# A change to a kernel

A Trainium2 kernel in raw Bass. Each change is traced through the code before it is run; then its result is given, and at the end why.

## The inputs

From the reference program:

~~~python
D_MODEL = 1024
BATCH = 1
SEQ = 512
DEPTH = 1
DEC_BATCH = 1
DEC_SEQ = 2048
PAST_LEN = 128
D_PLE = 256
RW_HEADS = 8
RW_HEAD_DIM = 64
RW_WIDTH = RW_HEADS * RW_HEAD_DIM
W_LORA = 64
A_LORA = 64
RW_CONV_COLS = 3 * RW_WIDTH + 2 * W_LORA + A_LORA
DA_HEADS = 4
DA_QK_DIM = 64
DA_V_DIM = 2 * DA_QK_DIM
DA_WIDTH = DA_HEADS * DA_V_DIM
MIX_WIDTH = RW_WIDTH + DA_WIDTH
IN_COLS = RW_CONV_COLS + RW_WIDTH + 4 * DA_WIDTH
CONV_WIDTH = 3
Q_BLOCK = 128
NORM_EPS = 1e-6
LN_X_EPS = 64e-5
KK_EPS = 1e-12
ALIBI_MAX_BIAS = 8.0
kernel_name = 'hybrid_rwkv7_diffattn_encoder'
_drawn_inputs = setup_inputs
def setup_inputs(seed: int = 0) -> dict:
    key = jax.random.key(seed)
    ks = jax.random.split(key, 32)
    f32 = jnp.float32
    def nrm(k, shape, s):
        return s * jax.random.normal(k, shape, f32)
    return {
        'x_prompt': nrm(ks[0], (BATCH, SEQ, D_MODEL), 1.0),
        'x_sample': nrm(ks[1], (DEC_BATCH, DEC_SEQ, D_MODEL), 1.0),
        'p_prompt': nrm(ks[2], (DEPTH, BATCH, SEQ, D_PLE), 1.0),
        'p_sample': nrm(ks[3], (DEPTH, DEC_BATCH, DEC_SEQ, D_PLE), 1.0),
        'norm_pre': 1.0 + nrm(ks[4], (DEPTH, D_MODEL), 0.05),
        'w_in': nrm(ks[5], (DEPTH, D_MODEL, IN_COLS), D_MODEL ** -0.5),
        'w_out': nrm(ks[6], (DEPTH, MIX_WIDTH, D_MODEL), MIX_WIDTH ** -0.5),
        'rw_conv_w': jnp.array([0.25, 1.0, 0.25], f32)[None, :, None]
                     + nrm(ks[7], (DEPTH, CONV_WIDTH, RW_CONV_COLS), 0.05),
        'rw_conv_b': nrm(ks[8], (DEPTH, RW_CONV_COLS), 0.01),
        'rw_w0': nrm(ks[9], (DEPTH, 2, RW_WIDTH), 1.0) - 0.5,
        'rw_w_up': nrm(ks[10], (DEPTH, 2, W_LORA, RW_WIDTH), 0.5 * W_LORA ** -0.5),
        'rw_a0': nrm(ks[11], (DEPTH, RW_WIDTH), 0.1),
        'rw_a_up': nrm(ks[12], (DEPTH, A_LORA, RW_WIDTH), 0.5 * A_LORA ** -0.5),
        'rw_k_k': 0.85 + nrm(ks[13], (DEPTH, RW_WIDTH), 0.05),
        'rw_k_a': 1.0 + nrm(ks[14], (DEPTH, RW_WIDTH), 0.05),
        'rw_r_k': nrm(ks[15], (DEPTH, RW_HEADS, RW_HEAD_DIM), 0.1),
        'rw_ln_g': 1.0 + nrm(ks[16], (DEPTH, RW_WIDTH), 0.05),
        'rw_ln_b': nrm(ks[17], (DEPTH, RW_WIDTH), 0.01),
        'da_q_norm': 1.0 + nrm(ks[18], (DEPTH, 2, DA_QK_DIM), 0.05),
        'da_k_norm': 1.0 + nrm(ks[19], (DEPTH, 2, DA_QK_DIM), 0.05),
        'da_lambda': nrm(ks[20], (DEPTH, 4, DA_QK_DIM), 0.1),
        'da_subln': 1.0 + nrm(ks[21], (DEPTH, DA_V_DIM), 0.05),
        'ple_proj': nrm(ks[22], (DEPTH, D_PLE, D_MODEL), D_PLE ** -0.5),
        'ple_norm': 1.0 + nrm(ks[23], (DEPTH, D_MODEL), 0.05),
        'ple_gate_w': nrm(ks[24], (DEPTH, D_MODEL, D_MODEL), D_MODEL ** -0.5),
        'ple_gate_b': nrm(ks[25], (DEPTH, D_MODEL), 0.01),
    }
def setup_inputs(seed=0):
    import zlib
    import numpy as np
    out = dict(_drawn_inputs(seed))
    spreads = {}
    factors = {'rw_conv_b': 8.0,
     'rw_a0': 3.01,
     'rw_k_k': 43.654,
     'rw_ln_g': 3.323,
     'rw_ln_b': 35.426,
     'da_q_norm': 4.342,
     'da_k_norm': 4.274,
     'da_subln': 4.184,
     'ple_norm': 2.705,
     'ple_gate_b': 35.044}
    for name, (base, spread) in spreads.items():
        noise = np.random.default_rng([zlib.crc32(name.encode()), seed]).standard_normal(out[name].shape)
        drawn = base * np.exp(spread * noise) if base else spread * noise
        out[name] = __import__('jax').numpy.asarray(drawn.astype(out[name].dtype))
    for name, factor in factors.items():
        out[name] = (out[name] * factor).astype(out[name].dtype)
    return out
~~~

## The kernel

This version passes the check below. Parts that the changes do not touch are left out, as marked.

~~~python
import concourse.bass as bass
from concourse import mybir
from contextlib import ExitStack
F32 = mybir.dt.float32
ALU = mybir.AluOpType
ACT = mybir.ActivationFunctionType
AX = mybir.AxisListType
D_MODEL = 1024
D_PLE = 256
RW_HEADS, RW_DIM = 8, 64
RW_WIDTH = RW_HEADS * RW_DIM
LORA = 64
# ... lines 13 to 16 left out
P = 128
# ... lines 18 to 33 left out
    def sb(self, name, shape):
        return self.ctx.enter_context(self.nc.sbuf_tensor(f"{self.name}_{name}", shape, F32))
# ... lines 36 to 49 left out
PK_AR, PK_BK, PK_V, PK_RKK, PK_END = 0, 512, 1024, 1152, 1280
A_SLOT, R_SLOT = (0, 1), (1, 0)
# ... lines 52 to 64 left out
    for at, v in ((T_A0, a0[0]), (T_KK, k_k[0]), (T_KA, k_a[0])):
# ... lines 66 to 68 left out
def conv_phase(nc, pack_room, corner_room, w, x_pair, qk_first, u_room, early, tokens, sequences, x_d, norm_pre, w_in, ident_d, uT_d, packs, ablk, w_up, a_up, vectors, table, full):
# ... lines 70 to 72 left out
    G = RW_WIDTH // P
# ... lines 74 to 77 left out
    with Phase(nc, "cv") as ph:
# ... lines 79 to 89 left out
        ident = ph.sb("ident", [P, P])
# ... lines 91 to 108 left out
        pk = pack_room[:, :].rearrange("p (q n) -> p q n", q=NQ)
# ... lines 110 to 128 left out
        R, V = 0, 1
# ... lines 130 to 152 left out
        def turned(c):
            return 2 * c + 2 + (E if c else 0)
# ... lines 155 to 235 left out
            def setup(ins):
                nonlocal n
                n += 1
                ins.then_inc(s["setup"], 1)
                pool.wait_ge(s["setup"], n)
# ... lines 241 to 269 left out
        def _(act):
# ... lines 271 to 323 left out
            def decays(k):
# ... lines 325 to 330 left out
                at = (k % G) * NB * NQ + (k // G) * NQ + 1
# ... lines 332 to 397 left out
        def _(dve):
# ... lines 399 to 409 left out
            def x_evict(c, grp):
# ... lines 411 to 418 left out
                ins = nc.vector.tensor_tensor(uT[b % 2][:, 4 * grp:4 * grp + 4, 1 + t * P:1 + t * P + P], turns[:, :].rearrange("p (k t) -> p k t", k=4),
# ... lines 420 to 540 left out
        def _(pe):
# ... lines 542 to 598 left out
            def sums(k):
                pe.wait_ge(s["sq_ready"], k + 1)
                if k:
                    pe.wait_ge(s["root_ready"], k)
                else:
                    pe.wait_ge(s["table_ready"], 1)
                pe.wait_ge(s["xt_evac"], 2 * min(k + 5, NT))
                nc.tensor.matmul(stb[:, :], block_ones[:, :], sq[:, :], start=True, stop=True).then_inc(s["ss_ready"], 1)
            def corners(k):
# ... lines 608 to 612 left out
                own = pk_of(k)
                if k:
                    pe.wait_ge(s["am_evac"], 2 * k)
                for d in range(2):
                    a_at, b_at = PK_AR + 256 * d + P * A_SLOT[d], PK_BK + 256 * d
                    rows_at, cols_at = (b_at, a_at) if d == 0 else (a_at, b_at)
                    for q in range(NQ):
                        for i in range(2):
                            for h in range(2):
                                hs = slice(64 * h, 64 * h + 64)
                                at = 64 * (NQ * d + q)
# ... lines 624 to 689 left out
def rest_phase(nc, following, room, w_in_place, first_u, qk, u_room, early, late, tokens, uT_d, w_in, q_gain, k_gain, ident_d, q_kT, v_tok, gates, ablk, tblk, nblk):
    NT = tokens // P
    NJ = NT // 4
    G = RW_WIDTH // P
    B = 64
    SHORT = 9
    with Phase(nc, "rs") as ph:
        tok_out = [ph.sb(f"tok_out{i}", [P, 3, 512]) for i in range(2)]
        qk_out = [ph.sb(f"qk_out{i}", [P, 2, 4, P]) for i in range(2)]
        tt = [ph.sb("tt0", [P, B, B]), room[:, :].rearrange("p (j t) -> p j t", j=B)]
# ... lines 700 to 704 left out
        ident = ph.sb("ident", [P, P])
# ... lines 706 to 711 left out
        tr = ph.banks("tr", 2)
# ... lines 713 to 723 left out
        t_v, n_v = (t.rearrange("(b u) (d l) e -> d b u l e", u=4 * G, d=2) for t in (tblk, nblk))
# ... lines 725 to 813 left out
        def _(act):
            def turned(t):
                if t == 0:
                    act.wait_ge(s["gains_ready"], 4)
                act.wait_ge(s["tr_ready"], 2 * t + 1)
                if t >= 2:
                    act.wait_ge(s[f"qk_stored{t % 2}"], 32 * (t // 2))
                for h in range(DA_HEADS):
                    nc.scalar.activation(qk_out[t % 2][:, 0, h, :], tr[0][:, h * P:h * P + P], ACT.Identity, scale=gains[:, h:h + 1]).then_inc(s["tr_evac"], 1)
                act.wait_ge(s["tr_ready"], 2 * t + 2)
                nc.scalar.activation(qk_out[t % 2][:, 1, :, :].rearrange("p h t -> p (h t)"), tr[1][:, :], ACT.Identity, scale=gains[:, 4:5]).then_inc(s["tr_evac"], 1)
# ... lines 825 to 891 left out
        def _(dve):
            st = Steps(dve, s["step"], 0)
            def solve(i):
                for j, k in pieces[i] if i < len(pieces) else []:
# ... lines 896 to 915 left out
                    else:
                        last.then_inc(s["solved"], 1)
                        dve.wait_ge(s["solved"], j + 1)
# ... lines 919 to 925 left out
            for t in range(NT):
# ... lines 927 to 929 left out
                if t == 0:
                    dve.wait_ge(s["const"], 96)
# ... lines 932 to 939 left out
        def _(pe):
            def turn(t):
                pe.wait_ge(s["qkn"], 16 * t + 16)
                for i in range(2):
                    if t:
                        pe.wait_ge(s["tr_evac"], 5 * t - (1 - i))
                    for h in range(4):
                        last = nc.tensor.transpose(tr[i][:, h * P:(h + 1) * P], qk[t % 2][:, (4 * i + h) * P:(4 * i + h + 1) * P], ident[:, :])
                    last.then_inc(s["tr_ready"], 1)
            for n, (t, u) in enumerate(order):
                b, half = t // 2, slice(t % 2 * P, t % 2 * P + P)
                if t % 2 == 0 and b and u == 0:
                    pe.wait_ge(s[f"u_in{b % 2}"], 16 * (b // 2) + 16 * (b % 2))
                w, at = (w_in_place, 512 * u) if u < 3 else (w_gates, 512 * (u - 3))
# ... lines 954 to 963 left out
                for k in range(KC):
                    last = nc.tensor.matmul(tm[n % 6][:, :], uT[b % 2][:, k, half], w[:, k, at:at + 512], start=(k == 0), stop=(k == KC - 1))
                last.then_inc(s["tm_ready"], 1)
                if u == (2 if t == NT - 1 else 4) and t:
                    if t == 1:
# ... lines 969 to 974 stand in the diff
        self.room = pack_room
        self.pk = [pack_room[:, PK_END * i:PK_END * i + PK_END] for i in range(2)]
        self.lanes = pack_room[:, 2 * PK_END:2 * PK_END + 3 * 512]
        self.tt = [self.lanes[:, 512 * i:512 * i + 512].rearrange("p (u c) -> p u c", u=4) for i in range(3)]
        self.carry_in = self.lanes[:, 1024:1536].rearrange("p (d n) -> p d n", d=2)
        self.mask = mask_room[:, 0:896].rearrange("p (d n) -> p d n", d=2)
        self.ident = mask_room[:, 896:1024]
        self.s = {n: nc.alloc_semaphore(f"un_{n}") for n in ("in0", "in1", "in2", "st0", "st1", "st2", "ident", "masked", "zeroed")}
        self.carried = nc.alloc_semaphore("ch_carry0")
        self.blocks = packs.shape[0] // 16
        self.t_v, self.n_v = (t.rearrange("n (u i) (s t) -> n i s u t", i=2, t=64) for t in (tblk, nblk))
    def lane(self, n):
        g, b, q = n // (4 * self.blocks), n // 4 % self.blocks, n % 4
        return 16 * b + 4 * g + q
    def masks(self, pool):
        n = 0
        def step(ins):
            nonlocal n
            n += 1
            ins.then_inc(self.s["masked"], 1)
            pool.wait_ge(self.s["masked"], n)
        step(self.nc.gpsimd.memset(self.mask[:, :, :], 1.0))
        for d in range(2):
            sign = 1 if d == 0 else -1
            for at, compare in (((0, 128)[d], ALU.is_gt), ((128, 0)[d], ALU.is_ge), ((320, 256)[d], ALU.is_ge)):
                step(self.nc.gpsimd.affine_select(out=self.mask[:, d, at:at + P], in_=self.mask[:, d, at:at + P], compare_op=compare,
                                                  fill=0.0, base=0, pattern=[[sign, P]], channel_multiplier=-sign))
    def load_ident(self, sp):
        sp.dma_start(self.ident, self.ident_d).then_inc(self.s["ident"], 16)
    def load_pack(self, sp, n, pk):
        sp.dma_start(pk, self.packs[n]).then_inc(self.s[f"in{n % 3}"], 16)
    def load_solved(self, sp, n):
        for i in range(2):
            r = slice(64 * i, 64 * i + 64)
            sp.dma_start(self.tt[n % 3][r, :, 64 * i:64 * i + 64], self.t_v[self.lane(n)][i]).then_inc(self.s[f"st{n % 3}"], 16)
def unit_phase(nc, ahead, sequences, tokens, packs, tblk, nblk, carry, local, kept, ident_d, full, idle, late):
    G = RW_WIDTH // P
    NCH = tokens // P
    NI = G * NCH
    with Phase(nc, "un") as ph:
        ident, mask, tt = ahead.ident, ahead.mask, ahead.tt
# ... lines 1016 to 1042 stand in the diff
        s.update(late)
        ph.sems.extend(late.values())
        last_solved = 4 * (NCH // 4 - 1)
        def rest_stored(engine):
            engine.wait_ge(s["stored"], 64 * (NCH // 4))
            for i in range(2):
                engine.wait_ge(s[f"tok_stored{i}"], 48 * (NCH // 2))
                engine.wait_ge(s[f"qk_stored{i}"], 32 * (NCH // 2))
        SU_AK, SU_RK, SU_OFF, SU_RB = (0, 128), (128, 0), (256, 384), (320, 256)
        turns = range(-2, NI + 1)
        def real(n):
            return 0 <= n < NI
        def carry_at(n, rows, d, first, last):
# ... lines 1056 to 1061 stand in the diff
        def _(sp):
            def load_corners(n):
# ... lines 1064 to 1076 stand in the diff
                sp.wait_ge(s["own_evac"], n * 2 + 2)
# ... lines 1078 to 1084 stand in the diff
            for n in range(NI):
                if n + 4 < NI:
# ... lines 1087 to 1099 stand in the diff
                sp.dma_start(ahead.carry_in[:, d, :], carry.rearrange("c p d n -> c d p n")[first[d]][d]).then_inc(ahead.carried, 16)
            store(NI - 1)
            for i in range(3):
                sp.wait_ge(s[f"local{i}"], 16 * len(range(i, NI, 3)))
        @block.gpsimd
        def _(pool):
            n = 0
            def setup(ins):
                nonlocal n
                n += 1
                ins.then_inc(s["setup"], 1)
                pool.wait_ge(s["setup"], n)
# ... lines 1112 to 1122 stand in the diff
                pool.wait_ge(s[f"in{n % 3}"], n // 3 * 16 + 16)
                pool.wait_ge(s["fp_ready"], n * 2 + 2)
                for d in range(2):
                    r_at = PK_AR + 256 * d + P * R_SLOT[d]
                    nc.gpsimd.tensor_tensor(a[:, d, P:P + 64], ident2[:, :], f[:, d:d + 1].broadcast_to([P, 64]),
                                            ALU.mult).then_inc(s["ad_ready"], 1)
                    nc.gpsimd.tensor_scalar(a[:, d, 0:P], pk[n % 3][:, r_at:r_at + P], f[:, d:d + 1], None,
                                            ALU.mult).then_inc(s["ad_ready"], 1)
        @block.scalar
        def _(act):
            def own(n, h):
                hs, ys = halves(h)
                act.wait_ge(s["carry_evac"], n * 4 + 2 * h + 2)
                if n == NCH and h == 0:
                    rest_stored(act)
                nc.scalar.copy(carry_at(n, hs, slice(0, 2), 192, 256), ob[h][hs, 384:512].rearrange("p (d c) -> p d c", d=2)).then_inc(s["own_evac"], 1)
# ... lines 1139 to 1173 stand in the diff
            for h in range(2):
                act.dma_start(ident2[64 * h:64 * h + 64, :], ident_d[0:64, 0:64]).then_inc(s["const"], 16)
            first_corners(2)
            ahead.load_solved(act, 2)
            for n in turns:
# ... lines 1179 to 1219 stand in the diff
                    if n == NCH:
                        rest_stored(dve)
# ... lines 1222 to 1276 stand in the diff
                    off = ar + 64 if d == 0 else ar
                    b_at = PK_BK + 256 * d
                    for h in range(2):
                        hs, ys = halves(h)
                        mm(sc[d][h][:, 256:448], p_[hs, b_at:b_at + P], p_[hs, off:off + 192], start=True, stop=True)
                    for h in range(2):
                        hs, ys = halves(h)
                        mm(sc[d][h][:, 0:256], p_[hs, b_at + P:b_at + 256], p_[hs, ar:ar + 256], start=True, stop=True).then_inc(s["sc_ready"], 1)
# ... lines 1285 to 1322 stand in the diff
                pe.wait_ge(s["wz_evac"], n + 1)
# ... lines 1324 to 1365 stand in the diff
    NCH = tokens // P
    with Phase(nc, "ch") as ph:
        cb = [units.carry_in] + [units.room[:, 512 * i:512 * i + 512].rearrange("p (d n) -> p d n", d=2) for i in range(3)]
        H = [units.room[:, 1536 + 512 * i:2048 + 512 * i].rearrange("p (u c) -> p u c", c=64) for i in range(2)]
        ysum = ph.sb("ysum", [P, NCH, G * P])
        hb = ph.banks("hb", 2)
        yb = ph.banks("yb", 4)
        s = {n: ph.sem(n) for n in ("carry1", "carry2", "carry3", "h_ready", "h_evac", "y_ready", "y_evac", "first_stored", "ident")}
        s["carry0"] = units.carried
        ph.sems.append(units.carried)
        loaded = [ph.sem(f"local{c}") for c in range(NCH)]
        block = ph.ctx.enter_context(nc.Block())
        carry_v = carry.rearrange("c p d n -> c d p n")
        local_v = local.rearrange("(g c) p k n -> c k p g n", g=G)
        steps = [(i, first, t, (t, 2 * first + count - 1 - t), t - first >= count // 2)
                 for i, (first, count) in enumerate(sequences) for t in range(first, first + count)]
# ... lines 1382 to 1386 left out
        def _(sp):
            for i, first, t, chunk, last in steps:
                if t >= 4:
                    sp.wait_ge(s["y_evac"], 2 * t - 6)
                for d in range(2 if t else 0):
                    sp.dma_start(cb[t % 4][:, d, :], carry_v[chunk[d]][d]).then_inc(s[f"carry{t % 4}"], 16)
            sp.dma_start(ident[:, :], ident_d).then_inc(s["ident"], 16)
            for part in range(4):
                following.load(sp, part)
            sp.wait_ge(s["ident"], 16)
# ... lines 1397 to 1400 left out
        def _(act):
            def local_in(step):
                i, first, t, chunk, last = step
# ... lines 1404 to 1408 left out
            for i, first, t, chunk, last in steps:
# ... lines 1410 to 1412 left out
                if last:
                    act.wait_ge(s["y_evac"], 2 * t + 2)
# ... lines 1415 to 1418 left out
        def _(dve):
            for part in range(8):
                following.distances(dve, part)
            for i, first, t, chunk, last in steps:
# ... lines 1423 to 1429 left out
                for d in range(2):
                    ins = nc.vector.tensor_tensor(new[:, G * d + 1:G * d + G, :], update[:, G * d + 1:G * d + G, :],
# ... lines 1432 to 1439 left out
                    nc.vector.tensor_tensor(ysum[:, c, :], yb[2 * (t % 2) + d][:, :], ysum[:, c, :], ALU.add).then_inc(s["y_evac"], 1)
        @block.tensor
        def _(pe):
            for i, first, t, chunk, last in steps:
# ... lines 1444 to 1447 left out
                for d, g, h in units:
                    hs, u = slice(64 * h, 64 * h + 64), G * d + g
# ... lines 1450 to 1453 left out
                for d, g, h in units:
                    hs, ys = slice(64 * h, 64 * h + 64), slice(64 - 64 * h, 128 - 64 * h)
                    ins = nc.tensor.matmul(yb[2 * (t % 2) + d][ys, P * g:P * g + P], old[hs, G * d + g, :], carry_at(t, chunk, hs, d, g, 0, P), start=True, stop=True)
                ins.then_inc(s["y_ready"], 1)
class Ahead:
    def __init__(self, nc, ctx, name, first, count, q_kT, v_tok, last=False, spare=None):
        t0, S, HD = first * P, count * P, DA_HEADS
        self.nc, self.S = nc, S
        def room(n, used, least):
            return ctx.enter_context(nc.sbuf_tensor(f"{name}_{n}", [P, max(used, least) if last else used], F32))
        self.k_room, self.v_room = room("kT", HD * S, KC * D_MODEL), room("v", count * DA_WIDTH, KC * D_MODEL)
        self.q0_room, self.wide_room = room("qz0", HD * P, 0), room("wide", 2 * S - P, 3584)
# ... lines 1466 to 1489 left out
class OutputAhead:
    def __init__(self, nc, ctx, idle, last, spare, y, o_tok, local, gates, rows, w_out):
        G = RW_WIDTH // P
        self.nc, self.last, self.G = nc, last, G
# ... lines 1494 to 1496 left out
        self.st = ctx.enter_context(nc.sbuf_tensor("fn_st", [P, 4, 24], F32))
# ... lines 1498 to 1505 left out
        self.bonus, self.ln_g, self.ln_b, self.subln = [ctx.enter_context(nc.sbuf_tensor(f"fn_{n}", shape, F32)) for n, shape in (
# ... lines 1507 to 1556 left out
    def vector_part(self, dve, steps, part, turned, all_turned):
        s, st = self.s, self.st
        tt, ts, reduce = self.nc.vector.tensor_tensor, self.nc.vector.tensor_scalar, self.nc.vector.tensor_reduce
# ... lines 1560 to 1569 left out
        ys, os_ = per_head(y, 64), per_head(o, P)
# ... lines 1571 to 1625 left out
def attention_phase(nc, name, first, count, q_kT, o_tok, lam_d, ident, here, following, output):
    S = count * P
    W = min(S, 1024)
    NG = S // W
    PIECES = W // 512
    GP = 2 * NG * PIECES
    R = max(1, S // 1024)
    BR = count // R
# ... lines 1634 to 1637 left out
    with Phase(nc, name) as ph:
# ... lines 1639 to 1717 left out
        def _(act):
# ... lines 1719 to 1723 left out
            def turned(g, r):
                if g >= 2 and r == 0:
                    act.wait_ge(s["pv_ready"], g - 1)
                act.wait_ge(s["tp_ready"], R * g + r + 1)
                for i, half in enumerate((lower, upper)):
                    nc.scalar.copy(attT[g % 2][:, BR * r:BR * r + BR, half],
                                   tb[i][:, 0:64 * BR].rearrange("p (c q) -> p c q", q=64)).then_inc(s["tp_evac"], 1)
# ... lines 1731 to 1756 left out
        def _(dve):
            first_steps = Steps(dve, output.s["first_step"], 0) if output else None
            def reduce(g, k):
# ... lines 1760 to 1770 left out
                for i in range(PIECES):
                    at, last = k * W + 512 * i, k == NG - 1 and i == PIECES - 1
# ... lines 1773 to 1792 left out
            def joined(g):
                dve.wait_ge(s["pv_ready"], g + 1)
                if g >= 2:
                    dve.wait_ge(s["o_done"], g - 1)
                nc.vector.tensor_scalar(o2[:, g % 2, :], pb[1][:, 0:P], ri[:, g % HD, 0:1], None, ALU.mult).then_inc(s["half_evac"], 1)
# ... lines 1798 to 1829 left out
        def _(pe):
            def scores(g, k):
                n, h = g // HD, g % HD
                if k == 0:
                    if h == 0:
                        pe.wait_ge(s[f"q{n % 2}"], 16 * (n // 2) + 16)
                    if n == 0:
                        pe.wait_ge(s[f"k{h}"], 16)
                for c in range(W // 512):
                    at = k * W + c * 512
                    for m, rows in enumerate((lower, upper)):
                        if k:
                            pe.wait_ge(s["red"], reduced(g, 0, c, m))
                        elif g:
                            pe.wait_ge(s["red"], reduced(g - 1, NG - 1, c, m))
                        nc.tensor.matmul(gb[m][:, c * 512:(c + 1) * 512], qz[n % 2][rows, h, :], kT[rows, h, at:at + 512], start=True, stop=True).then_inc(s["sc_ready"], 1)
            def turn(g, r):
# ... lines 1847 to 1852 left out
                for c in range(BR):
                    at = (BR * r + c) * P
# ... lines 1855 to 1895 left out
def output_phase(nc, tokens, x_d, p_d, y, local, gates, o_tok, h_d, out_d, w_out, ple_proj, gate_w, rows, ident, here):
    G = RW_WIDTH // P
    NP = tokens // (2 * P)
    HALF = D_MODEL // 2
    Q = KC // 2
# ... lines 1901 to 1904 left out
    with Phase(nc, "fn") as ph:
        wo, wg, wt, yy, st, pT, ejunk = here.wo, here.wg, here.wt, here.yy, here.st, here.pT, here.ejunk
        wp = ph.sb("wp", [P, 2, D_MODEL])
        yb, o, gt, bonus = here.yb, here.o, here.gt, here.bonus
# ... lines 1909 to 1917 left out
        tr = ph.banks("tr", 2)
# ... lines 1919 to 2339 left out
    NI = G * (tokens // P)
# ... lines 2341 to 2351 left out
    local = scratch("local", (NI, P, 2, P))
# ... lines 2353 to 2371 left out
        ident = ctx.enter_context(nc.sbuf_tensor("ident", [P, P], F32))
        ahead = Ahead(nc, ctx, "at0", *sequences[0], q_kT, v_tok)
# ... lines 2374 to 2402 left out
~~~

## The check

Each version is built for the chip and then run in the instruction-level simulator with its race detector on. The run must end, and the outputs must be finite and agree with the reference within bounds. A version can fail by a data race, a semaphore race, a deadlock, NaN or inf, wrong values, a read of memory that it has not written, or a refusal by the build. The simulator fills memory that was never written with NaN and refuses most reads of bytes that still belong to an earlier tile.

## Change 1, to the kernel above

~~~diff
--- before.py
+++ after.py
@@ -969,6 +969,9 @@
                         pe.wait_ge(s["const"], 96)
                     turn(t - 1)
             turn(NT - 1)
+TK_V, TK_A, TK_BK, TK_BONUS, TK_ONE = 0, 64, 192, 448, 450
+TK_X = TK_ONE
+TK_HEAD, TK_END = (0, TK_X + 256), 2 * TK_ONE + 256
 class UnitAhead:
     def __init__(self, nc, pack_room, mask_room, packs, tblk, nblk, ident_d):
         self.nc, self.packs, self.ident_d = nc, packs, ident_d
@@ -1016,27 +1019,24 @@
         ident2 = ph.sb("ident2", [P, 64])
         pair = ph.sb("pair", [P, 2])
         pk = [*ahead.pk, ph.sb("pk2", [P, PK_END])]
-        tf = [ph.sb(f"tf{i}", [P, 2, 64]) for i in range(3)]
+        tf = [t.rearrange("p (d h c) -> p d h c", d=2, h=2) for t in (idle.q0_room[:, 0:256], idle.q0_room[:, 256:512], ph.sb("tf2", [P, 256])[:, :])]
         su = [ph.sb(f"su{i}", [P, 2, 2, 448])[:, :, :, :] for i in range(2)] + [idle.k_room[:, 0:1792].rearrange("p (d h n) -> p d h n", d=2, h=2)]
-        vz = [ph.sb(f"vz{i}", [P, P])[:, :] for i in range(2)] + [idle.v_room[:, 512:640]]
-        bk_tok = [ph.sb(f"bk_tok{i}", [P, 2, 2, P])[:, :, :, :] for i in range(2)] + [idle.v_room[:, 0:512].rearrange("p (k d c) -> p k d c", k=2, d=2)]
-        ax = [ph.sb(f"ax{i}", [P, 2, 2, P]) for i in range(2)]
-        xf = [ph.sb(f"xf{i}", [P, 2, 64]) for i in range(2)]
+        tk = [ph.sb(f"tk{i}", [P, TK_END])[:, :] for i in range(2)] + [idle.v_room[:, 0:TK_END]]
+        xf = [idle.v_room[:, 1552 + 128 * i:1680 + 128 * i].rearrange("p (h c) -> p h c", h=2) for i in range(2)]
         wz = [ph.sb(f"wz{i}", [P, 2, 2, P]) for i in range(2)]
-        fp = [idle.v_room[:, 640 + 2 * i:642 + 2 * i] for i in range(3)]
-        bn = [idle.v_room[:, 648 + 2 * i:650 + 2 * i] for i in range(3)]
-        ad = [ph.sb(f"ad{i}", [P, 2, 192])[:, :, :] for i in range(2)] + [idle.v_room[:, 656:1040].rearrange("p (d n) -> p d n", d=2)]
+        fp = [idle.v_room[:, 1160 + 2 * i:1162 + 2 * i] for i in range(3)]
+        ad = [ph.sb(f"ad{i}", [P, 2, 192])[:, :, :] for i in range(2)] + [idle.v_room[:, 1168:1552].rearrange("p (d n) -> p d n", d=2)]
         carry_out = [ph.sb(f"carry_out{i}", [P, 2, 256]) for i in range(2)]
         local_out = [ph.sb(f"local_out{i}", [P, 2, P]) for i in range(3)]
         sc = [ph.banks(f"sc{d}", 2) for d in range(2)]
-        tr = sc[0]
         xq = ph.banks("xq", 1)[0]
         wb = ph.banks("wb", 1)[0]
         ob = ph.banks("ob", 2)
+        tr = [wb, xq]
         s = {n: ph.sem(n) for n in (
-            "const", "setup", "tf0", "tf1", "tf2", "fp_ready", "ad_ready", "sc_ready", "su_done", "va_ready", "va_evac", "bk_ready", "bk_evac",
+            "const", "setup", "tf0", "tf1", "tf2", "tt_clear", "fp_ready", "ad_ready", "sc_ready", "su_done", "tk_ready", "tk_evac",
             "bonus_done", "x_ready", "x_evac", "xf_ready", "xf_evac", "q_ready", "q_evac", "wz_ready", "wz_evac",
-            "out_ready", "carry_evac", "y_evac", "own_evac", "sum_evac", "carry0", "carry1", "local0", "local1", "local2")}
+            "out_ready", "carry_evac", "y_evac", "own_evac", "carry0", "carry1", "local0", "local1", "local2")}
         block = ph.ctx.enter_context(nc.Block())
         s.update(ahead.s)
         ph.sems.extend(ahead.s.values())
@@ -1056,6 +1056,16 @@
             if n < NCH:
                 return carry_out[n % 2][rows, d, first:last]
             return kept[rows, n - NCH, d, first:last]
+        def v_of(n, h):
+            at = TK_HEAD[h] + TK_V
+            return tk[n % 3][:, at:at + 64]
+        def bk_of(n, k, d, h):
+            at = TK_HEAD[h] + TK_BK + 128 * k + 64 * d
+            return tk[n % 3][:, at:at + 64]
+        def ax_of(n, d, h):
+            a, x = TK_HEAD[h] + TK_A + 64 * d, TK_X + 128 * h + 64 * d
+            first, apart = min(a, x), abs(a - x)
+            return tk[n % 3][:, first:first + 2 * apart].rearrange("p (k c) -> p k c", k=2)[:, :, 0:64]
         def halves(h):
             return slice(64 * h, 64 * h + 64), slice(64 - 64 * h, 128 - 64 * h)
         @block.sync
@@ -1064,13 +1074,13 @@
                 if n == last_solved:
                     sp.wait_ge(s["stored"], 64 * (NCH // 4))
                 for i in range(2):
-                    sp.dma_start(tf[n % 3][64 * i:64 * i + 64, :, :], ahead.n_v[ahead.lane(n)][i][:, 2 * i:2 * i + 2, :]).then_inc(s[f"tf{n % 3}"], 16)
+                    sp.dma_start(tf[n % 3][64 * i:64 * i + 64, i, :, :], ahead.n_v[ahead.lane(n)][i][:, 2 * i:2 * i + 2, :]).then_inc(s[f"tf{n % 3}"], 16)
             def next_pack(n):
                 sp.wait_ge(s["ad_ready"], 4 * (n - 3) + 4)
-                sp.wait_ge(s["bk_ready"], n - 2)
+                sp.wait_ge(s["sc_ready"], 4 * (n - 3) + 4)
                 ahead.load_pack(sp, n, pk[n % 3][:, :])
             def next_corners(n):
-                sp.wait_ge(s["xf_ready"], n - 2)
+                sp.wait_ge(s["xf_ready"], 2 * (n - 2))
                 load_corners(n)
             def store(n):
                 sp.wait_ge(s["carry_evac"], n * 4 + 4)
@@ -1078,7 +1088,7 @@
                 if n < NCH:
                     sp.dma_start(carry[n], carry_out[n % 2][:, :, :]).then_inc(s[f"carry{n % 2}"], 16)
                 sp.wait_ge(s["bonus_done"], n * 2 + 2)
-                sp.wait_ge(s["sum_evac"], n * 2 + 2)
+                sp.wait_ge(s["y_evac"], n * 2 + 2)
                 sp.dma_start(local[n], local_out[n % 3][:, :, :]).then_inc(s[f"local{n % 3}"], 16)
             next_pack(3)
             next_corners(3)
@@ -1087,13 +1097,13 @@
                     next_pack(n + 4)
                     next_corners(n + 4)
                 if n + 3 < NI:
-                    sp.wait_ge(s["wz_ready"], n + 1)
+                    sp.wait_ge(s["wz_ready"], 2 * (n + 1))
                     ahead.load_solved(sp, n + 3)
                 if n:
                     store(n - 1)
             first = (0, sequences[0][1] - 1)
             last_use = max(n for n in range(NI) if n % 3 == 2)
-            sp.wait_ge(s["wz_ready"], last_use + 1)
+            sp.wait_ge(s["wz_ready"], 2 * (last_use + 1))
             for i in range(2):
                 sp.wait_ge(s[f"carry{i}"], NCH * 8)
             for d in range(2):
@@ -1112,11 +1122,17 @@
             setup(nc.gpsimd.memset(pair[:, :], 0.0))
             for h in range(2):
                 setup(nc.gpsimd.memset(pair[64 * h:64 * h + 64, h:h + 1], 1.0))
-            assert n == 3
+            for t in tf:
+                for d in range(2):
+                    setup(nc.gpsimd.memset(t[64 - 64 * d:128 - 64 * d, d, :, :], 0.0))
+            assert n == 9
             pool.wait_ge(s["const"], 32)
             for n in range(NI):
                 f, a = fp[n % 3], ad[n % 3]
                 if n >= 3:
+                    pool.wait_ge(s["wz_ready"], 2 * (n - 2))
+                    for d in range(2):
+                        nc.gpsimd.memset(tt[n % 3][64 * d:64 * d + 64, 2 * d:2 * d + 2, 64 - 64 * d:128 - 64 * d], 0.0).then_inc(s["tt_clear"], 1)
                     pool.wait_ge(s["carry_evac"], 4 * (n - 3) + 4)
                 for d in range(2):
                     nc.gpsimd.tensor_copy(f[:, d:d + 1], full[:, n + 2 * d:n + 2 * d + 1, d]).then_inc(s["fp_ready"], 1)
@@ -1139,35 +1155,30 @@
             def y_part(n, h):
                 hs, ys = halves(h)
                 if h == 0:
-                    act.wait_ge(s["out_ready"], n + 1)
-                    if n >= 3:
-                        act.wait_ge(s[f"local{n % 3}"], n // 3 * 16)
+                    act.wait_ge(s["out_ready"], 2 * (n + 1))
                 nc.scalar.copy(local_out[n % 3][ys, 0, :], ob[h][ys, 0:P]).then_inc(s["y_evac"], 1)
             def joined(n):
-                act.wait_ge(s["wz_ready"], n + 1)
+                act.wait_ge(s["wz_ready"], 2 * (n + 1))
                 if n >= 2:
-                    act.wait_ge(s["out_ready"], n - 1)
+                    act.wait_ge(s["out_ready"], 2 * (n - 1))
                 nc.scalar.copy(wz[n % 2][:, :, :, :].rearrange("p d h c -> p (d h c)"), wb[:, :]).then_inc(s["wz_evac"], 1)
             def turned(n):
-                act.wait_ge(s["va_ready"], n + 1)
+                act.wait_ge(s["tk_ready"], 2 * n + 2)
                 if n >= 3:
-                    act.wait_ge(s["out_ready"], n - 2)
+                    act.wait_ge(s["out_ready"], 2 * (n - 2))
                     act.wait_ge(s["bonus_done"], 2 * (n - 2))
-                if n >= 2:
-                    act.wait_ge(s["wz_ready"], n - 1)
-                nc.scalar.copy(vz[n % 3], tr[0][:, 0:P]).then_inc(s["va_evac"], 1)
                 for h in range(2):
-                    nc.scalar.copy(ax[n % 2][:, :, h, 64 * h:64 * h + 64], tr[0][:, P:3 * P].rearrange("p (d c) -> p d c", d=2)[:, :, 64 * h:64 * h + 64]).then_inc(s["va_evac"], 1)
-                nc.scalar.copy(bn[n % 3], tr[0][:, 3 * P:3 * P + 2]).then_inc(s["va_evac"], 1)
-                act.wait_ge(s["bk_ready"], n + 1)
-                nc.scalar.copy(bk_tok[n % 3].rearrange("p k d c -> p (k d c)"), tr[1][:, :]).then_inc(s["bk_evac"], 1)
+                    nc.scalar.copy(tk[n % 3][:, TK_HEAD[h]:TK_HEAD[h] + TK_ONE], tr[h][:, 0:TK_ONE]).then_inc(s["tk_evac"], 1)
             def bonus(n):
-                act.wait_ge(s["va_evac"], 4 * n + 4)
+                act.wait_ge(s["tk_evac"], 2 * n + 2)
+                if n >= 3:
+                    act.wait_ge(s[f"local{n % 3}"], n // 3 * 16)
                 for h in range(2):
-                    nc.scalar.activation(local_out[n % 3][:, 1, 64 * h:64 * h + 64], vz[n % 3][:, 64 * h:64 * h + 64], ACT.Copy, scale=bn[n % 3][:, h:h + 1]).then_inc(s["bonus_done"], 1)
+                    at = TK_HEAD[h] + TK_BONUS + h
+                    nc.scalar.activation(local_out[n % 3][:, 1, 64 * h:64 * h + 64], v_of(n, h), ACT.Copy, scale=tk[n % 3][:, at:at + 1]).then_inc(s["bonus_done"], 1)
             def first_corners(n):
                 for i in range(2):
-                    act.dma_start(tf[n % 3][64 * i:64 * i + 64, :, :], ahead.n_v[ahead.lane(n)][i][:, 2 * i:2 * i + 2, :]).then_inc(s[f"tf{n % 3}"], 16)
+                    act.dma_start(tf[n % 3][64 * i:64 * i + 64, i, :, :], ahead.n_v[ahead.lane(n)][i][:, 2 * i:2 * i + 2, :]).then_inc(s[f"tf{n % 3}"], 16)
             first_corners(0)
             ahead.load_pack(act, 2, pk[2][:, :])
             first_corners(1)
@@ -1179,41 +1190,41 @@
                 if real(n - 1):
                     y_part(n - 1, 0)
                     y_part(n - 1, 1)
+                if real(n + 2):
+                    turned(n + 2)
+                if real(n - 1):
                     own(n - 1, 0)
+                    own(n - 1, 1)
                 if real(n):
                     joined(n)
-                if real(n - 1):
-                    own(n - 1, 1)
-                    bonus(n - 1)
-                if real(n + 2):
-                    turned(n + 2)
+                    bonus(n)
         @block.vector
         def _(dve):
             def masked(n, d):
                 if n >= 3:
-                    dve.wait_ge(s["out_ready"], n - 2)
+                    dve.wait_ge(s["out_ready"], 2 * (n - 2))
                 for h in range(2):
                     dve.wait_ge(s["sc_ready"], n * 4 + 2 * d + h + 1)
                     nc.vector.tensor_tensor(su[n % 3][:, d, h, :], sc[d][h][:, 0:448], mask[:, d, :], ALU.mult).then_inc(s["su_done"], 1)
             def solved(n):
-                dve.wait_ge(s["q_ready"], n + 1)
+                dve.wait_ge(s["q_ready"], 2 * (n + 1))
                 for d in range(2):
                     r, c = slice(64 * d, 64 * d + 64), slice(64 - 64 * d, 128 - 64 * d)
                     nc.vector.tensor_copy(tt[n % 3][r, 2 * d:2 * d + 2, c], xq[r, 384:512].rearrange("p (h c) -> p h c", h=2)).then_inc(s["q_evac"], 1)
             def off_block(n):
-                dve.wait_ge(s["xf_ready"], n + 1)
+                dve.wait_ge(s["xf_ready"], 2 * (n + 1))
                 if n >= 2:
-                    dve.wait_ge(s["q_ready"], n - 1)
+                    dve.wait_ge(s["q_ready"], 2 * (n - 1))
                 nc.vector.tensor_copy(xf[n % 2][:, :, :].rearrange("p h c -> p (h c)"), xq[:, 256:384]).then_inc(s["xf_evac"], 1)
             def inner_part(n):
-                dve.wait_ge(s["x_ready"], n + 1)
-                if n >= 2:
-                    dve.wait_ge(s["wz_ready"], n - 1)
-                nc.vector.tensor_copy(ax[n % 2][:, :, :, :].rearrange("p d h c -> p d (h c)")[:, :, 64:192], xq[:, 0:256].rearrange("p (d c) -> p d c", d=2)).then_inc(s["x_evac"], 1)
+                dve.wait_ge(s["x_ready"], 2 * (n + 1))
+                if n >= 3:
+                    dve.wait_ge(s["wz_ready"], 2 * (n - 2))
+                nc.vector.tensor_copy(tk[n % 3][:, TK_X:TK_X + 256], xq[:, 0:256]).then_inc(s["x_evac"], 1)
             def sums(n, h):
                 hs, ys = halves(h)
                 if h == 0:
-                    dve.wait_ge(s["out_ready"], n + 1)
+                    dve.wait_ge(s["out_ready"], 2 * (n + 1))
                     dve.wait_ge(s["ad_ready"], n * 4 + 4)
                     if 2 <= n < NCH:
                         dve.wait_ge(s[f"carry{n % 2}"], n // 2 * 16)
@@ -1222,55 +1233,47 @@
                 for d in range(2):
                     nc.vector.scalar_tensor_tensor(carry_at(n, hs, d, 0, 192), ob[h][hs, 192 * d:192 * d + 192], fp[n % 3][hs, d:d + 1], ad[n % 3][hs, d, :],
                                                    ALU.mult, ALU.add).then_inc(s["carry_evac"], 1)
-                dve.wait_ge(s["y_evac"], n * 2 + h + 1)
-                nc.vector.tensor_tensor(local_out[n % 3][ys, 0, :], ob[h][ys, 192:192 + P], local_out[n % 3][ys, 0, :], ALU.add).then_inc(s["sum_evac"], 1)
             for n in turns:
                 if real(n - 1):
                     sums(n - 1, 0)
-                if real(n):
-                    solved(n)
+                    sums(n - 1, 1)
+                if real(n + 2):
+                    masked(n + 2, 0)
+                    masked(n + 2, 1)
                 if real(n + 1):
                     off_block(n + 1)
-                if real(n + 2):
-                    masked(n + 2, 0)
-                if real(n - 1):
-                    sums(n - 1, 1)
-                if real(n + 2):
-                    masked(n + 2, 1)
-                if real(n + 1):
                     inner_part(n + 1)
+                    solved(n + 1)
         @block.tensor
         def _(pe):
             pe.wait_ge(s["ident"], 16)
             mm = nc.tensor.matmul
-            def off_blocks(n):
-                pe.wait_ge(s["su_done"], 4 * n + 4)
-                pe.wait_ge(s[f"tf{n % 3}"], n // 3 * 32 + 32)
+            def turned(n):
+                p_ = pk[n % 3]
+                pe.wait_ge(s[f"in{n % 3}"], n // 3 * 16 + 16)
+                if n == 0:
+                    pe.wait_ge(s["setup"], 9)
                 if n:
-                    pe.wait_ge(s["xf_evac"], n)
-                    pe.wait_ge(s["x_evac"], n)
+                    pe.wait_ge(s["tk_evac"], 2 * n)
+                if n >= 3:
+                    pe.wait_ge(s["wz_evac"], n - 2)
+                if n >= 2:
+                    pe.wait_ge(s["xf_evac"], n - 1)
+                    pe.wait_ge(s["x_evac"], n - 1)
+                    pe.wait_ge(s["q_evac"], 2 * (n - 1))
                 for h in range(2):
-                    for d in range(2):
-                        r, e = slice(64 * d, 64 * d + 64), slice(64 - 64 * d, 128 - 64 * d)
-                        last = mm(xq[e, 256 + 64 * h:320 + 64 * h], su[n % 3][r, d, h, SU_OFF[d]:SU_OFF[d] + 64], tf[n % 3][r, h, :], start=True, stop=True)
-                last.then_inc(s["xf_ready"], 1)
-            def joined(n):
-                pe.wait_ge(s["xf_evac"], n + 1)
-                pe.wait_ge(s["x_evac"], n + 1)
-                pe.wait_ge(s[f"st{n % 3}"], n // 3 * 32 + 32)
-                if n:
-                    pe.wait_ge(s["q_evac"], 2 * n)
-                for h in range(2):
-                    for d in range(2):
-                        r, e = slice(64 * d, 64 * d + 64), slice(64 - 64 * d, 128 - 64 * d)
-                        last = mm(xq[r, 384 + 64 * h:448 + 64 * h], xf[n % 2][e, h, :], tt[n % 3][e, 2 * d + h, e], start=True, stop=True)
-                last.then_inc(s["q_ready"], 1)
+                    hs, ys = halves(h)
+                    mm(tr[h][:, TK_BONUS:TK_BONUS + 2], p_[hs, PK_RKK:PK_RKK + P], pair[hs, :], start=True, stop=True)
+                blocks = [PK_V] + [PK_AR + 256 * d + P * A_SLOT[d] for d in range(2)] + [PK_BK + 256 * (k % 2) + P * (k // 2) for k in range(4)]
+                for k, at in enumerate(blocks):
+                    for h in range(2):
+                        hs, ys = halves(h)
+                        last = nc.tensor.transpose(tr[h][:, 64 * k:64 * k + 64], p_[hs, at:at + P], ident[hs, hs])
+                        if k == 6:
+                            last.then_inc(s["tk_ready"], 1)
             def scores(n):
                 p_ = pk[n % 3]
-                pe.wait_ge(s[f"in{n % 3}"], n // 3 * 16 + 16)
                 if n:
-                    pe.wait_ge(s["va_evac"], 4 * n)
-                    pe.wait_ge(s["bk_evac"], n)
                     pe.wait_ge(s["su_done"], 4 * n)
                 for d in range(2):
                     ar = PK_AR + 256 * d
@@ -1285,38 +1288,46 @@
             def applied(n):
                 pe.wait_ge(s["q_evac"], 2 * n + 2)
                 pe.wait_ge(s["x_evac"], n + 1)
-                pe.wait_ge(s["va_evac"], 4 * n + 3)
+                pe.wait_ge(s["tk_evac"], 2 * min(n + 2, NI - 1) + 1)
                 if n:
                     pe.wait_ge(s["wz_evac"], n)
                 for d in range(2):
                     for h in range(2):
                         u = 2 * d + h
-                        last = mm(wb[:, P * u:P * u + P], tt[n % 3][:, u, :], ax[n % 2][:, d, h, :], start=True, stop=True)
-                last.then_inc(s["wz_ready"], 1)
+                        for c in range(2):
+                            cs = slice(64 * c, 64 * c + 64)
+                            last = mm(wb[cs, P * u:P * u + P], tt[n % 3][:, u, cs], ax_of(n, d, h), start=True, stop=True)
+                            if u == 3:
+                                last.then_inc(s["wz_ready"], 1)
+            def off_blocks(n):
+                pe.wait_ge(s["su_done"], 4 * n + 4)
+                pe.wait_ge(s[f"tf{n % 3}"], n // 3 * 32 + 32)
+                pe.wait_ge(s["tk_evac"], 2 * min(n + 1, NI - 1) + 2)
+                for h in range(2):
+                    for d in range(2):
+                        e = slice(64 - 64 * d, 128 - 64 * d)
+                        last = mm(xq[e, 256 + 64 * h:320 + 64 * h], su[n % 3][:, d, h, SU_OFF[d]:SU_OFF[d] + 64], tf[n % 3][:, d, h, :], start=True, stop=True)
+                        if h == 1:
+                            last.then_inc(s["xf_ready"], 1)
             def inner(n):
-                pe.wait_ge(s["su_done"], 4 * n + 4)
-                pe.wait_ge(s["va_evac"], 4 * n + 1)
-                pe.wait_ge(s["xf_evac"], n + 1)
-                if n:
-                    pe.wait_ge(s["q_evac"], 2 * n)
-                    pe.wait_ge(s["x_evac"], n)
                 for d in range(2):
                     for h in range(2):
-                        last = mm(xq[:, 128 * d + 64 * h:128 * d + 64 * h + 64], su[n % 3][:, d, h, SU_AK[d]:SU_AK[d] + P], vz[n % 3][:, 64 * h:64 * h + 64], start=True, stop=True)
-                last.then_inc(s["x_ready"], 1)
-            def turned(n):
-                p_ = pk[n % 3]
-                pe.wait_ge(s["su_done"], 4 * n + 2)
-                if n == 0:
-                    pe.wait_ge(s["setup"], 3)
-                mm(tr[0][:, 384:386], p_[:, PK_RKK:PK_RKK + P], pair[:, :], start=True, stop=True)
-                for k, at in enumerate([PK_V] + [PK_AR + 256 * d + P * A_SLOT[d] for d in range(2)]):
-                    last = nc.tensor.transpose(tr[0][:, k * P:(k + 1) * P], p_[:, at:at + P], ident[:, :])
-                last.then_inc(s["va_ready"], 1)
-                for k in range(4):
-                    at = PK_BK + 256 * (k % 2) + P * (k // 2)
-                    last = nc.tensor.transpose(tr[1][:, k * P:(k + 1) * P], p_[:, at:at + P], ident[:, :])
-                last.then_inc(s["bk_ready"], 1)
+                        for c in range(2):
+                            cs = slice(64 * c, 64 * c + 64)
+                            last = mm(xq[cs, 128 * h + 64 * d:128 * h + 64 * d + 64], su[n % 3][:, d, h, SU_AK[d] + 64 * c:SU_AK[d] + 64 * c + 64], v_of(n, h), start=True, stop=True)
+                            if d == 1 and h == 1:
+                                last.then_inc(s["x_ready"], 1)
+            def joined(n):
+                pe.wait_ge(s["xf_evac"], n + 1)
+                pe.wait_ge(s[f"st{n % 3}"], n // 3 * 32 + 32)
+                if n >= 3:
+                    pe.wait_ge(s["tt_clear"], 2 * (n - 2))
+                for h in range(2):
+                    for d in range(2):
+                        r, e = slice(64 * d, 64 * d + 64), slice(64 - 64 * d, 128 - 64 * d)
+                        last = mm(xq[r, 384 + 64 * h:448 + 64 * h], xf[n % 2][:, h, :], tt[n % 3][:, 2 * d + h, e], start=True, stop=True)
+                        if h == 1:
+                            last.then_inc(s["q_ready"], 1)
             def into(out, lhsT, rhs, fresh=False):
                 return mm(out, lhsT, rhs, start=fresh, stop=True, skip_group_check=True)
             def full_outputs(n):
@@ -1324,42 +1335,44 @@
                 if n:
                     pe.wait_ge(s["carry_evac"], 4 * n)
                     pe.wait_ge(s["own_evac"], 2 * n)
-                    pe.wait_ge(s["sum_evac"], 2 * n)
+                    pe.wait_ge(s["y_evac"], 2 * n)
                 for d in range(2):
                     for h in range(2):
-                        into(ob[h][:, 192 * d:192 * d + P], wz[n % 2][:, d, h, :], su[n % 3][:, d, h, SU_RB[d]:SU_RB[d] + P], d == 0)
+                        hs, ys = halves(h)
+                        rb = su[n % 3][:, d, h, SU_RB[d]:SU_RB[d] + P]
+                        into(ob[h][hs, 192 * d:192 * d + P], wz[n % 2][:, d, h, hs], rb, d == 0)
+                        into(ob[h][ys, 0:P], wz[n % 2][:, d, h, ys], rb, d == 0)
             def half_outputs(n):
                 own = [slice(64 * h, 64 * h + 64) for h in range(2)]
-                V = [vz[n % 3][:, 64 * h:64 * h + 64] for h in range(2)]
-                bk, w = bk_tok[n % 3], wz[n % 2]
-                pe.wait_ge(s["bk_evac"], n + 1)
+                V = [v_of(n, h) for h in range(2)]
+                w = wz[n % 2]
                 for d in range(2):
                     for h in range(2):
-                        into(ob[h][own[h], 384 + 64 * d:448 + 64 * d], bk[:, 1, d, own[h]], V[h])
+                        into(ob[h][own[h], 384 + 64 * d:448 + 64 * d], bk_of(n, 1, d, h), V[h])
                 for d in range(2):
                     for h in range(2):
-                        into(ob[h][own[1 - h], 192 * d:192 * d + P], V[h], su[n % 3][:, d, h, SU_RK[d]:SU_RK[d] + P])
+                        into(ob[h][own[1 - h], 0:P], V[h], su[n % 3][:, d, h, SU_RK[d]:SU_RK[d] + P])
                 for d in range(2):
                     for h in range(2):
-                        into(ob[h][own[h], 384 + 64 * d:448 + 64 * d], bk[:, 0, d, own[h]], w[:, d, h, own[1 - h]])
+                        into(ob[h][own[h], 384 + 64 * d:448 + 64 * d], bk_of(n, 0, d, h), w[:, d, h, own[1 - h]])
                     for h in range(2):
-                        last = into(ob[h][own[h], 192 * d + P:192 * d + 192], w[:, d, h, own[h]], bk[:, 0, d, own[h]])
-                last.then_inc(s["out_ready"], 1)
+                        last = into(ob[h][own[h], 192 * d + P:192 * d + 192], w[:, d, h, own[h]], bk_of(n, 0, d, h))
+                        if d == 1:
+                            last.then_inc(s["out_ready"], 1)
             for n in turns:
-                if real(n + 1):
-                    off_blocks(n + 1)
-                if real(n):
-                    joined(n)
                 if real(n + 2):
+                    turned(n + 2)
                     scores(n + 2)
                 if real(n):
                     applied(n)
                 if real(n + 1):
+                    off_blocks(n + 1)
                     inner(n + 1)
-                if real(n + 2):
-                    turned(n + 2)
                 if real(n):
                     full_outputs(n)
+                if real(n + 1):
+                    joined(n + 1)
+                if real(n):
                     half_outputs(n)
 def chain_phase(nc, units, tokens, sequences, carry, local, kept, y, following, ident, ident_d):
     G = RW_WIDTH // P
~~~

### Trace

1. The diff in order.
- New constants lay out a token tile. `TK_X` = 450, `TK_HEAD` = (0, 706), `TK_END` = 1156.
- `vz`, `bk_tok`, `ax`, `bn` fold into `tk[0..2]`. `tf` gets a direction axis and moves partly to `idle.q0_room`; `xf`, `fp`, `ad` sit in `idle.v_room`.
- `tr` moves from `sc[0]` to `[wb, xq]`.
- Semaphores: `tk_ready`/`tk_evac` replace `va_*`/`bk_*`, `tt_clear` is new, `sum_evac` goes. `xf_ready`, `x_ready`, `q_ready`, `wz_ready`, `out_ready` now count 2 per unit.
- SP: wait counts double; `next_pack` waits `sc_ready`.
- Pool: six `tf` memsets, and `tt` clears from n = 3.
- ACT and DVE: turn order changes, and `sums` loses its y addition.
- PE: `turned` uses 64-row halves, outputs are split in 64-partition halves, order changes, several waits are removed.

2. Layout. Head 0 is columns 0:450, X 450:706, head 1 706:1156. `ax_of` for h = 0, d = 1: a = 128, x = 514, apart 386, slice 128:900, giving A then X. For h = 1, d = 1: a = 834, x = 642, apart 192, slice 642:1026, giving X then A. The old `ax` held A at `64 * h`, the same order. `inner` writes X at `128 * h + 64 * d`, matching `TK_X + 128 * h + 64 * d`.

3. Rooms. `v_room`: tk 0:1156, fp 1160:1166, ad 1168:1552, xf 1552:1808, disjoint. If the first sequence has 4 blocks the room holds 2048 columns and `q0_room` 512; the calling lines are left out. Named tiles shrink: 2944 columns go, 2312 + 256 come. Setup counts 1 + 2 + 6 = 9, matching `assert n == 9`.

4. Are `tf` zeros in place before use? The memset covers rows `64 - 64 * d` on of direction d, the DMA the other rows. `turned(0)` waits `setup` 9, and `off_blocks` waits `tf`. Closed.

5. `joined` now contracts over 128 rows, so `tt[r, 2d+h, e]` must be zero. From n = 3, Pool waits `wz_ready` 2(n-2), so `applied(n-3)` is done, then clears. PE waits `tt_clear` 2(n-2): 2 at n = 3, 4 at n = 4. For n < 3 it rests on whoever raises `zeroed`, whose lines are left out.

6. Accumulation in `ob`. With d = 0, `hs` and `ys` writes each carry start on their own quadrants; d = 1 does not. The Trainium skill's PSUM page says start clears bits over bank × written quadrants, and later unflagged writes overwrite clear columns and add to set ones. Columns 192:320 overwrite, `ys` 0:128 adds both directions, 384:512 overwrites then adds. The dropped DVE addition is thereby covered.

7. Deadlock by turns. In turn t PE needs `tk_evac` 2(t+2), from ACT turn t-1; `su_done` 4(t+2), from DVE turn t-1; `q_evac` 2t+2, from `solved(t)` in DVE turn t-1. `applied(t)` needs the first copy of `turned(t+2)`, which needs `out_ready` 2t and `bonus_done` 2t, both from turn t-1. At the end `min(n + 2, NI - 1)` caps the count. No cycle found.

8. Reuse of `wb` and `xq` by `turned(m)`. Its waits are `tk_evac` 2m, `wz_evac` m-2, `xf_evac` m-1, `x_evac` m-1, `q_evac` 2(m-1). The last earlier PE writers are `applied(m-3)` and `joined(m-2)`, both covered. Afterwards `applied` waits for the head-0 copy out of `wb`, and `off_blocks` for both copies. Row tiles of the two heads go to different banks. Closed.

9. Other reuse. `inner_part(n)` waits `wz_ready` 2(n-2) before overwriting X. ACT `turned(n)` waits `out_ready` 2(n-2) and `bonus_done`. The `local` wait moved into `bonus(n)`, which runs in turn n, before `y_part(n)` in turn n+1. `own` still waits `carry_evac`, keeping ACT and DVE apart on one quadrant of `ob`.

10. The removed PE waits on `xq`. It is one bank: X in 0:256, xf in 256:384, q in 384:512. The old `inner` had `pe.wait_ge(s["xf_evac"], n + 1)` and `q_evac`, although it writes none of those columns. The old `off_blocks` waited `x_evac` n, and the old `joined` waited `x_evac` n + 1. None of these protects bytes; each keeps PE off the bank while DVE reads it. What replaces them?

11. Turn -1, unit 0. `off_blocks(0)` raises `xf_ready` to 2 with its h = 1 matmuls. The next PE instructions are `inner(0)`, whose body has no wait: eight matmuls into `xq[cs, ...]`, covering all four quadrants. DVE `off_block(0)` waits only `dve.wait_ge(s["xf_ready"], 2 * (n + 1))`, i.e. 2, then copies `xq[:, 256:384]` on all partitions. PE writes and a DVE read of the same bank and quadrants then run with nothing ordering them.

12. Can something delay one side? `masked(1, *)` precedes `off_block(0)` on DVE, but it only shifts time and PE never waits on the copy. `inner` takes its operands from waits inside `off_blocks`, all met earlier. The PSUM page states that a TensorE write and a VectorE read on one bank × quadrant collide even on disjoint columns, and that hardware does not arbitrate.

13. A second case: `joined(0)` waits `xf_evac` 1, `st0` 32, but not `x_evac`. DVE `inner_part(0)` starts at `x_ready` 2 and reads `xq[:, 0:256]`, while `joined(0)` writes `xq[r, 384:512]`. `full_outputs` lies between only from turn 0 on, and its waits concern `wz` and `ob`. This pair is also unordered, and both repeat for every unit.

14. Weighing. Layout, counts, accumulation and turn order hold where printed; the initial zeroing of `tt` is not visible. The unordered `xq` accesses occur at unit 0, before any output, and no line closes them. If the detector judged only byte overlap, the version could pass; the old waits, pointless for bytes, suggest that banks matter. The forecast is a PSUM bank conflict on `xq` between `inner(0)` and `off_block(0)`.

Verdict before the run: it fails with a data race (chance of passing: 29 in 100).

### Result

The version failed with a data race.

~~~text
PsumBankConflict: PSUM bank conflict (core 0): DVE READ(un_xq0) and the earlier PE WRITE(un_xq0) both use PSUM bank 4, partitions 0-31, and nothing orders them: the earlier instruction is PE instruction #3028 and engine DVE is only synchronized with PE instructions through #3021.
Prior Instruction I-15119 :  PE Matmult out=[dt.float32@un_xq0_set+192:[[512, 64], [1, 64]]] in=[dt.float32@un_tk0_set+706:[[1156, 128], [1, 64]], dt.float32@un_su0_set+1472:[[1792, 128], [1, 64]]] start_tensor_calc=True stop_tensor_calc=True tile_size=(128, 64) tile_position=(0, 0)  update:S[un_x_ready]++1
Current Instruction I-13055 : DVE TensorCopy wait:S[un_xf_ready]>=2 out=[dt.float32@at0_v_set+1552:[[2048, 128], [1, 128]]] in=[dt.float32@un_xq0_set+256:[[512, 128], [1, 128]]]  update:S[un_xf_evac]++1
~~~

## Trying a fix

Step 11 found this: PE #3028, from `inner`, writes `un_xq0` while DVE `off_block`, released at `un_xf_ready` 2 and synchronized only through #3021, reads bank 4. Step 13 names the twin in `joined`. The DVE copy must wait for `inner`, and `joined` for `x_evac`.

~~~diff
--- before.py
+++ after.py
@@ -1214,4 +1214,5 @@
             def off_block(n):
                 dve.wait_ge(s["xf_ready"], 2 * (n + 1))
+                dve.wait_ge(s["x_ready"], 2 * (n + 1))
                 if n >= 2:
                     dve.wait_ge(s["q_ready"], 2 * (n - 1))
@@ -1320,4 +1321,5 @@
             def joined(n):
                 pe.wait_ge(s["xf_evac"], n + 1)
+                pe.wait_ge(s["x_evac"], n + 1)
                 pe.wait_ge(s[f"st{n % 3}"], n // 3 * 32 + 32)
                 if n >= 3:
~~~

Both DVE copies now follow the last `inner` matmul of each column half, and `joined` follows both copies, so PE stays off `xq` during the reads. `inner` needs nothing from `off_block` of the same unit, so the added waits close no cycle. The remaining risk is a hidden fault, chiefly the initial zeros of `tt` for the first three units, which rest on left-out lines. A pass is likely. Chance of passing: 82 in 100.

The patched version failed with a data race.

~~~text
RaceCondition: Serialization hazard (Pool instruction with Q7 core 4 writing SBUF partitions 64-79 then Pool instruction with Q7 core 0 writing SBUF partitions 64-79): the earlier instruction is Pool instruction #223 and engine Pool is only synchronized with Pool instructions through #219 when the current instruction issues; two Q7 cores both reading, or both writing, the same 16 SBUF partitions at the same time can corrupt data and hang the Pool engine (seen on trn2 hardware). Make the Pool engine wait for the earlier instruction's completion before it issues the current one.
Earlier instruction:
[cut]
~~~

### A second try, on top of the first

The run no longer reports `xq`; a hazard on Pool, which the first fault hid, now shows. Pool #223 has core 4 on partitions 64-79, so it spans all 128: likely unit n-1's last `tensor_scalar` into `a`. The current instruction has core 0 there, so it starts at 64: the d = 1 `memset` of `tt`, added by the change. Synchronization through #219 fits `fp_ready`, waited before four unwaited `ad_ready` instructions, #220 to #223; `wz_ready` 2(n-2) covers only older units. The message's tail is cut. The pairing recurs after the clear, where `tensor_copy` has core 4 on those partitions without a wait on `tt_clear`. Pool must wait for `ad_ready` 4n before clearing and `tt_clear` 2(n-2) afterwards; the setup memsets are each waited already.

~~~diff
--- before.py
+++ after.py
@@ -1132,6 +1132,8 @@
                 if n >= 3:
                     pool.wait_ge(s["wz_ready"], 2 * (n - 2))
+                    pool.wait_ge(s["ad_ready"], 4 * n)
                     for d in range(2):
                         nc.gpsimd.memset(tt[n % 3][64 * d:64 * d + 64, 2 * d:2 * d + 2, 64 - 64 * d:128 - 64 * d], 0.0).then_inc(s["tt_clear"], 1)
+                    pool.wait_ge(s["tt_clear"], 2 * (n - 2))
                     pool.wait_ge(s["carry_evac"], 4 * (n - 3) + 4)
                 for d in range(2):
~~~

Units 0 to n-1 raise `ad_ready` exactly 4n times, and units 3 to n raise `tt_clear` 2(n-2) times, so both waits count only earlier Pool instructions and cannot deadlock. The two memsets themselves cover different partitions, so no wait is needed between them. What remains is a fault still hidden, such as the first zeros of `tt` or the use of the idle rooms in left-out lines; a pass is more likely than not. Chance of passing: 83 in 100.

The patched version passed the check.

The passing run confirms the last patch, with the first try's waits in place, in the simulator; the version was not run on a chip. Bank `xq` and Pool are cured by real order. Neither Pool wait was run alone. `ad_ready` also holds the d = 0 `memset`, which puts no other core on the partitions of those instructions and does not need this wait. Given up are the overlap of `off_block` with `inner`, of `joined` with `inner_part`, and of the clears with neighbouring Pool work.

## Why change 1 failed

The first rule: a TensorE write and a VectorE read of one PSUM bank and quadrant must be ordered, even on disjoint columns, as the Trainium skill's PSUM page states. Before the change, `pe.wait_ge(s["xf_evac"], n + 1)` in `inner` and `pe.wait_ge(s["x_evac"], n + 1)` in `joined` gave that order, protecting the bank rather than bytes.

The second rule: a Pool instruction counts its Q7 cores from its start partition, and, by the Trainium skill's GPSIMD page, program order does not hold one core back for another. Instructions that put different cores on the same 16 partitions, both reading or both writing, need a wait or an explicit drain between them. Before the change the unit loop's Pool instructions all covered the 128 partitions, so each core kept its own.

A chip is harmed when the PSUM accesses overlap: the PSUM page measures an error and wrong data for this pairing. The hazard of two cores on the same partitions is real on trn2 as well.

The trace in hindsight. Step 11 decided it: `inner(0)` has no wait while `off_block(0)` waits only on `xf_ready` 2, the very pair reported.

Step 12 is false in "PE never waits on the copy": `joined(0)` waits `pe.wait_ge(s["xf_evac"], n + 1)`, and so do later `turned` calls with m - 1. What holds is that no such wait stands before `inner(0)`.

Step 13's second fault, `joined` without `x_evac`, is real by the printed lines, but no run reported it by itself. The patched version adds that wait.

Step 5 followed the clears of `tt` through `wz_ready` and `tt_clear` but not the Q7 cores, and so missed the Pool hazard that the second run reported. Its first `tt` zeroing stays on left-out lines; the pass of the patched version is consistent with zeros there.

The first result settles step 14's doubt: the detector reported a pair on disjoint columns of one bank, so it does not judge by byte overlap alone. With the `xq` pairs ordered, the second run still failed on the Pool hazard. Row length 2048 of `at0_v` agrees with step 3's four blocks. Step 1 is too broad on `ad`: only `ad[2]` sits in `idle.v_room`, while `ad[0]` and `ad[1]` stay `ph.sb` tiles.

To carry over. When a change removes waits on a PSUM tile, list every column group sharing that bank and check that any two accesses by different engines among TensorE, VectorE and ScalarE to one quadrant of it are still ordered, since disjoint columns give no protection. When it adds a Pool instruction that starts at another partition than its neighbours and shares partitions with them, check the waits on both sides of it.
